# Two-layer token block: delta-rule mixing, cross-attention, feed-forward, latent attention, projection

A Trainium2 kernel in Tile, and a series of changes to it. Each change is traced through the code, then its result is given.

The kernel streams weight units from DRAM through `raw` buffers, splits each into a high part `whi` on the scalar engine and a remainder `wlo` on the vector engine, and multiplies them with activations that are split the same way. `jobB` gathers a 128-feature output for 256 tokens in one PSUM bank, while `jobA` gathers two 128-token halves in two banks. Each finished bank is handed to a post-processing generator, and `stream` advances all generators in `step` once after every unit. Activations live in the shared slot tags `s`, `h` and `c`, and at most four matmul banks are live. The framework orders engines and DMA queues by tracking which instruction reads and writes each tile, so a read waits for a write only if that write was emitted before it.

## The inputs

The reference program's inputs, by name, type and shape:

~~~text
x: float32 [1, 256, 2048]
mem: float32 [1, 256, 2048]
mix_norm: float32 [1, 2048]
w_mix_in: float32 [1, 2048, 7184]
gdn_conv: float32 [1, 4, 3072]
gdn_a_log: float32 [1, 8]
gdn_dt_bias: float32 [1, 8]
gdn_out_norm: float32 [1, 128]
sc_conv: float32 [1, 3, 1024]
w_mix_out: float32 [1, 2048, 2048]
xattn_norm: float32 [1, 2048]
mem_norm: float32 [1, 2048]
w_xq: float32 [1, 2048, 2048]
w_xk: float32 [1, 2048, 2048]
w_xv: float32 [1, 2048, 2048]
w_xo: float32 [1, 2048, 2048]
ffn_norm: float32 [1, 2048]
w_ffn_up: float32 [1, 2048, 11264]
ffn_conv: float32 [1, 3, 11264]
w_ffn_down: float32 [1, 5632, 2048]
final_norm: float32 [2048]
positions_2: int32 [1, 256]
g_pre_2: float32 [1, 2048]
w_in_2: float32 [1, 2048, 6472]
g_q_latent_2: float32 [1, 768]
w_uq_2: float32 [1, 768, 1536]
g_kv_latent_2: float32 [1, 512]
w_ukv_2: float32 [1, 512, 2048]
b_forget_2: float32 [1, 8]
w_out_2: float32 [1, 2048, 2048]
g_post_2: float32 [1, 2048]
~~~

## The kernel

This version passes the check below. Parts that the changes do not touch are left out, as marked.

~~~python
import math
from contextlib import ExitStack
import numpy as np
import concourse.bass as bass
import concourse.tile as tile
from concourse import mybir
F32 = mybir.dt.float32
F32R = mybir.dt.float32r
I32 = mybir.dt.int32
AF = mybir.ActivationFunctionType
ALU = mybir.AluOpType
AX = mybir.AxisListType
PSUM = bass.MemoryType.PSUM
MUL, ADD, SUB, MAXI, MINI = ALU.mult, ALU.add, ALU.subtract, ALU.max, ALU.min
P = 128
TOK = 256
D = 2048
KD = D // P
EPS = 1e-6
DFF = 5632
NFF = DFF // P
BIG = 1.0e30
_C = {}
_n = 0
for _name, _w in (
    ("mix", 16), ("xat", 16), ("memn", 16), ("ffn", 16), ("fin", 16), ("pre", 16),
    ("gconv", 96), ("sconv", 24), ("fconv", 264), ("gout", 1), ("gq", 6), ("gkv", 4),
    ("alog", 8), ("dtb", 8), ("bf", 8), ("invf", 1), ("sign", 1), ("hpi", 1),
):
    _C[_name] = (_n, _w)
    _n += _w
NCOL = _n
LEVELS = (16, 32, 64)
NMAT = 4 + len(LEVELS) + 2
MEM_AT = 100
WARM = 5
SECTIONS = ((0, 16), (16, 32), (32, 44))
class Ev:
    def __init__(self):
        self.ok = False
class XT(Ev):
    def __init__(self, b=None):
        super().__init__()
        if b is not None:
            self.make(b)
    def make(self, b):
        self.t = b.S("x", dt=F32R)
        self.hi = self.t[:, 0:TOK]
        self.lo = self.t[:, TOK : 2 * TOK]
class Job(list):
    def __init__(self):
        super().__init__()
        self.st = {"joined": False}
    def join(self):
        self.st["joined"] = len(self) == 2
        return self
class Half:
    def __init__(self, b, n):
        self.b, self.sl, self.ok = b, {}, [False] * n
    def __getitem__(self, i):
        if i // 2 not in self.sl:
            self.sl[i // 2] = self.b.S("hf")
        return self.sl[i // 2][:, (i % 2) * TOK : (i % 2 + 1) * TOK]
    def slab(self, j):
        self[2 * j]
        return self.sl[j]
def fl(ap):
    return ap.bitcast(F32)
def r3(ap, n):
    return ap.rearrange("p (a b) -> p a b", a=n)
def bc(col, n):
    return col.unsqueeze(2).to_broadcast([P, col.shape[1], n])
def bcm(mat, n):
    return mat.unsqueeze(1).to_broadcast([P, n, mat.shape[1]])
def block_rows(d):
    return bass.AP(tensor=d.tensor, offset=0, ap=[[P, P], [P * P + P, 4], [1, P]])
def block_diag(d):
    return bass.AP(tensor=d.tensor, offset=0, ap=[[16 * P + 16, 32], [P, 16], [1, 16]])
class Builder:
    LOOK_HI = 3
    LOOK_LO = 2
    NRAW = 8
    def __init__(self, ctx, tc, A):
        self.tc, self.nc, self.A = tc, tc.nc, A
        nc = self.nc
        self.V, self.AC, self.G, self.T = nc.vector, nc.scalar, nc.gpsimd, nc.tensor
        self.cp = ctx.enter_context(tc.tile_pool(name="cp", bufs=1))
        self.wp = ctx.enter_context(tc.tile_pool(name="wp", bufs=1))
        self.sp = ctx.enter_context(tc.tile_pool(name="sp", bufs=1))
        self.mp = ctx.enter_context(tc.tile_pool(name="mp", bufs=4, space=PSUM))
        self.dp = ctx.enter_context(tc.tile_pool(name="dp", bufs=1, space=bass.MemoryType.DRAM))
        self.qp = ctx.enter_context(tc.tile_pool(name="qp", bufs=4, space=PSUM))
        self.n = 0
        self.gens, self.fresh, self.posts = [], [], []
        self.psfree, self.mmlive = 4, 0
    def _t(self, pool, w, tag, bufs, nm, dt):
        self.n += 1
        return pool.tile([P, w], dt, tag=tag, bufs=bufs, name=f"{nm}{self.n}")
    def S(self, nm, dt=F32):
        return self._t(self.sp, 512, "s", 55, nm, dt)
    def H(self, nm):
        return self._t(self.sp, TOK, "h", 18, nm, F32)
    def Cc(self, nm):
        return self._t(self.sp, 16, "c", 40, nm, F32)
    def ps(self):
        assert self.psfree > 0
        self.psfree -= 1
        return self._t(self.qp, 512, "q", 4, "ps", F32)
    def psdone(self, n=1):
        self.psfree += n
    def pre(self):
        while not self.pres:
            yield
        return self.pres.pop(0)
    def col(self, name, i=0, n=1):
        o = _C[name][0] + i
        return self.cst[:, o : o + n]
    def add(self, gen):
        self.fresh.append(gen)
    def step(self):
        for g in list(self.gens):
            try:
                next(g)
            except StopIteration:
                self.gens.remove(g)
        self.gens += self.fresh
        self.fresh = []
    def need(self, ev):
        n = 0
        while not ev.ok:
            self.run_posts()
            self.step()
            n += 1
            assert n < 300, "work that never gets ready"
    def run_posts(self):
        while self.posts and all(e.ok for e in self.posts[0][0]):
            _, g = self.posts.pop(0)
            try:
                next(g)
                self.fresh.append(g)
            except StopIteration:
                pass
    def unit(self, src, F, mm, post=None):
        return (src, F, mm, post)
    def mmbank(self):
        n = 0
        while self.mmlive >= 4:
            self.run_posts()
            if self.mmlive >= 4:
                self.step()
            n += 1
            assert n < 300, "no bank gets free"
        self.mmlive += 1
        return self._t(self.mp, 512, "m", 4, "mm", F32)
    def rel(self):
        self.mmlive -= 1
    def highs(self, ps, hi, j0, xs, k0, n, first):
        for j in range(n):
            x = xs[k0 + j]
            self.need(x)
            self.T.matmul(ps, hi[:, (j0 + j) * P : (j0 + j + 1) * P], x.t, start=first and j == 0, stop=False)
    def lows(self, ps, lo, j0, xs, k0, n):
        for j in range(n):
            self.T.matmul(ps[:, 0:TOK], lo[:, (j0 + j) * P : (j0 + j + 1) * P], xs[k0 + j].hi,
                          start=False, stop=False)
    def blocks(self, ps, hi, lo, j0, xs, k0, n, first, last, held=()):
        m = n - 1 if last else n
        self.highs(ps, hi, j0, xs, k0, m, first)
        if last:
            self.need(xs[k0 + m])
        for h in held:
            self.lows(ps, *h)
        self.lows(ps, lo, j0, xs, k0, n)
        if last:
            self.T.matmul(ps, hi[:, (j0 + m) * P : (j0 + m + 1) * P], xs[k0 + m].t, start=first and m == 0, stop=True)
    def merge(self, ps, out):
        t = self.H("mg")
        self.AC.copy(t, ps[:, TOK:])
        yield
        self.V.tensor_tensor(out, ps[:, 0:TOK], t, ADD)
        self.rel()
    def times(self, ps, out, R):
        t = self.H("ms")
        yield from self.merge(ps, t)
        while not R.ok:
            yield
        dst = out
        if not isinstance(out, bass.AP):
            dst = yield from out
        self.V.tensor_tensor(dst, t, R.b, MUL)
        return dst
    def scaled_pre(self, ps, R):
        pre = []
        def get():
            pre.append((yield from self.pre()))
            return pre[0][:, 4:]
        yield from self.times(ps, get(), R)
        return pre[0]
    def jobB(self, w, ui, parts, xs, post, srcs=None):
        units, k0 = Job(), 0
        st = units.st
        K = sum(parts)
        for i, nk in enumerate(parts):
            def mm(hi, lo, k0=k0, nk=nk):
                if k0 == 0:
                    st["ps"] = self.mmbank()
                    if st["joined"]:
                        self.highs(st["ps"], hi, 0, xs, 0, nk, True)
                        st["held"] = [(lo, 0, xs, 0, nk)]
                        return
                self.blocks(st["ps"], hi, lo, 0, xs, k0, nk, k0 == 0, k0 + nk == K, st.pop("held", ()))
            last = i == len(parts) - 1
            pf = (lambda: [((), post(st["ps"]))]) if last else None
            src = self.A[w][ui + i] if srcs is None else srcs[i]
            units.append(self.unit(src, nk * P, mm, pf))
            k0 += nk
        return units
    def jobB_pair(self, w, ui, nk, xs, posts):
        st = {}
        def mm(hi, lo):
            for n in range(2):
                st[n] = self.mmbank()
                self.blocks(st[n], hi, lo, n * nk, xs, 0, nk, True, True)
        pf = lambda: [((), posts[n](st[n])) for n in range(2)]
        return [self.unit(self.A[w][ui], 2 * nk * P, mm, pf)]
    def jobA(self, w, ui, K, xs, post, ready=(), early=None):
        st, units, held = {}, [], []
        n = K // 2
        def half(hi, lo, i, t):
            for j in range(2):
                k = 2 * i + j
                x = xs[k]
                self.need(x)
                c, s, ps = slice(j * 512, (j + 1) * 512), slice(t * P, (t + 1) * P), st["ps"][t]
                self.T.matmul(ps, x.hi[:, s], hi[:, c], start=k == 0, stop=False)
                self.T.matmul(ps, x.hi[:, s], lo[:, c], start=False, stop=False)
                self.T.matmul(ps, x.lo[:, s], hi[:, c], start=False, stop=k == K - 1)
        for i in range(n):
            def mm(hi, lo, i=i):
                if i == 0:
                    st["ps"] = [self.mmbank(), self.mmbank()]
                half(hi, lo, i, 0)
                held.append((hi, lo, i))
                if early and n - 1 > i >= n - self.LOOK_LO - 2:
                    return
                if early and i == n - 1:
                    for _ in early(st["ps"][0]):
                        pass
                while held:
                    half(*held.pop(0), 1)
            last = i == n - 1
            pf = (lambda: [(ready, post(st["ps"]))]) if last else None
            units.append(self.unit(self.A[w][ui + i], 1024, mm, pf))
        return units
    @staticmethod
    def skew(jobs, m):
        out = []
        for i in range(max(len(j) for j in jobs[:m])):
            for j in jobs[:m]:
                if i < len(j):
                    out.append(j[i])
        for j in jobs[m:]:
            out += j.join()
        return out
    def load(self, i):
        if i < len(self.units):
            src, F = self.units[i][:2]
            r = self._t(self.wp, 1024, "raw", self.NRAW, "raw", F32)
            self.nc.sync.dma_start(r[:, 0:F], src[:, 0:F])
            self.raw[i] = r
    def split_hi(self, i):
        if i < len(self.units):
            F = self.units[i][1]
            hi = self._t(self.wp, 1024, "whi", self.LOOK_HI + 1, "whi", F32R)
            self.AC.copy(hi[:, 0:F], self.raw[i][:, 0:F])
            self.whi[i] = hi
    def split_lo(self, i):
        if i < len(self.units):
            F = self.units[i][1]
            lo = self._t(self.wp, 1024, "wlo", self.LOOK_LO + 2, "wlo", F32R)
            self.V.tensor_tensor(lo[:, 0:F], self.raw.pop(i)[:, 0:F], fl(self.whi[i][:, 0:F]), SUB)
            self.wlo[i] = lo
            self.load(i + self.NRAW)
    def stream(self, units, hooks):
        for i in range(len(self.whi), self.LOOK_HI):
            self.split_hi(i)
        for i in range(len(self.wlo), self.LOOK_LO):
            self.split_lo(i)
        for i, u in enumerate(units):
            self.split_hi(i + self.LOOK_HI)
            self.split_lo(i + self.LOOK_LO)
            for h in hooks.get(id(u), ()):
                h()
            u[2](self.whi.pop(i), self.wlo.pop(i))
            if u[3] is not None:
                self.posts += u[3]()
            self.run_posts()
            self.step()
        while self.posts or self.gens or self.fresh:
            self.run_posts()
            self.step()
    def split(self, src, x, s=slice(0, TOK)):
        self.AC.copy(x.hi[:, s], src)
        self.V.tensor_tensor(x.lo[:, s], src, fl(x.hi[:, s]), SUB)
    def rsq(self, v, w):
        y, q = self.Cc("ry")[:, 0:w], self.Cc("rq")[:, 0:w]
        self.AC.activation(y, v, AF.Sqrt)
        yield
        self.V.reciprocal(y, y)
        self.V.tensor_tensor(q, y, y, MUL)
        self.V.scalar_tensor_tensor(q, q, -0.5, v, MUL, MUL)
        self.V.scalar_tensor_tensor(y, q, 1.5, y, ADD, MUL)
        return y
    def split_tile(self, src):
        hi, lo = self.S("th", dt=F32R), self.S("tl", dt=F32R)
        self.AC.copy(hi, src)
        self.V.tensor_tensor(lo, src, fl(hi), SUB)
        return hi, lo
    def mm3(self, ps, a, b, first, last):
        self.T.matmul(ps, a[0], b[0], start=first, stop=False)
        self.T.matmul(ps, a[0], b[1], start=False, stop=False)
        self.T.matmul(ps, a[1], b[0], start=False, stop=last)
# ... lines 323 to 334 left out
    def spread(self, cols, n):
# ... lines 336 to 345 left out
        return ps
    def g_rms(self, R, acc, width):
        ps = yield from self.sums([acc])
        yield
        v = self.Cc("v")[:, 0:2]
        self.V.tensor_scalar(v, ps[:, 0:2], 1.0 / width, EPS, MUL, ADD)
        self.psdone()
        R.c = yield from self.rsq(v, 2)
        ps = yield from self.spread(R.c, 2)
        yield
        R.b = self.H("rb")
        self.AC.copy(R.b, ps[:, 0:TOK])
        self.psdone()
        R.ok = True
    def prep(self, src, gain, x, acc, first):
        self.AC.activation(x.hi, src, AF.Identity, scale=gain)
        if first:
# ... lines 363 to 369 left out
        x.ok = True
    def conv(self, pre, taps, K):
        t = self.H("cv")
        o = 4 - (K - 1)
# ... lines 374 to 380 left out
    def constants(self):
        nc, A = self.nc, self.A
        self.cst = self.cp.tile([P, NCOL], F32, name="cst")
        self.mats = self.cp.tile([P, NMAT * P], F32, name="mats")
        self.neg = self.cp.tile([P, 3 * P], F32, name="neg")
        self.mixg = self.cp.tile([P, KD], F32, name="mixg")
        nc.scalar.dma_start(self.mixg, A["cst"][:, 0:KD])
        m = lambda i: self.mats[:, i * P : (i + 1) * P]
        self.ident, self.ones, self.upper, self.causal = m(0), m(1), m(2), m(3)
        self.lev = [m(4 + i) for i in range(len(LEVELS))]
        self.eye16 = self.mats[:, (NMAT - 2) * P :]
        self.pres = [self.cp.tile([P, 4 + TOK], F32, name=f"pre{i}") for i in range(4)]
        for p in self.pres:
            self.G.memset(p[:, 0:4], 0.0)
    def late_constants(self):
        self.nc.sync.dma_start(self.mats, self.A["mats"])
        self.nc.sync.dma_start(self.cst, self.A["cst"])
    def bias(self):
        for i in (0, 2):
            self.G.tensor_copy(self.neg[:, i * P : (i + 1) * P], self.causal)
        self.G.memset(self.neg[:, P : 2 * P], 0.0)
    def first_x(self):
        nc = self.nc
        self.xs = [XT(self) for _ in range(KD)]
        raws = [self.S("xr") for _ in range(8)]
        def get(j, q):
            q.dma_start(raws[j], self.A["xT"][:, j * 512 : (j + 1) * 512])
        get(0, nc.sync)
        get(1, nc.scalar)
        self.load(0)
        get(3, nc.scalar)
        get(2, nc.sync)
        warm = self.Cc("warm")
        self.V.memset(warm, 0.0)
        self.AC.activation(warm, warm, AF.Identity)
        z = self.zero = self.S("zero")
        self.V.memset(z, 0.0)
        ps = self.ps()
        for _ in range(WARM):
            self.T.matmul(ps[:, 0:TOK], z[:, 0:P], z[:, 0:TOK], start=True, stop=True)
        self.psdone()
        self.load(1)
        for j in (4, 5):
            get(j, nc.sync)
        self.load(2)
        for j in (6, 7):
            get(j, nc.sync)
        for i in range(3, self.NRAW):
            self.load(i)
            if i == 4:
                self.late_constants()
        src = [raws[k // 2][:, (k % 2) * TOK : (k % 2 + 1) * TOK] for k in range(KD)]
        for k in range(KD):
            g, x = self.mixg[:, k : k + 1], self.xs[k]
            self.AC.activation(x.hi, src[k], AF.Identity, scale=g)
            self.V.scalar_tensor_tensor(x.lo, src[k], g, fl(x.hi), MUL, SUB)
            x.ok = True
            if k in (1, 7, 9):
                self.split_hi((1, 7, 9).index(k))
            if k in (7, 9):
                self.split_lo((7, 9).index(k))
        self.add(self.g_first(raws))
    def g_first(self, raws):
        sqs = []
        yield
        for j in range(8):
            sqs.append(self.S("sq"))
            self.AC.activation(sqs[j], raws[j], AF.Square)
            if 0 < j < 4:
                self.G.tensor_tensor(sqs[0], sqs[0], sqs[j], ADD)
            if j > 4:
                self.V.tensor_tensor(sqs[4], sqs[4], sqs[j], ADD)
            yield
        acc = sqs[0]
        self.G.tensor_tensor(acc, acc, sqs[4], ADD)
        self.bias()
        yield
        yield
        acc = [acc[:, i * TOK : (i + 1) * TOK] for i in range(2)]
        yield from self.g_rms(self.r_mix, acc, D)
        self.r2_mix = self.H("r2")
        self.G.tensor_tensor(self.r2_mix, self.r_mix.b, self.r_mix.b, MUL)
    def softplus(self, z, w):
        m, n, y, e = (self.Cc("sp")[:, 0:w] for _ in range(4))
        V = self.V
        V.tensor_scalar(m, z, 0.0, None, MAXI)
        V.scalar_tensor_tensor(n, z, -1.0, z, MUL, MINI)
        self.AC.activation(y, n, AF.Exp)
        yield
        V.tensor_scalar(n, y, 1.0, None, ADD)
        V.tensor_scalar(e, n, -1.0, None, ADD)
        V.tensor_tensor(e, y, e, SUB)
        self.AC.activation(y, n, AF.Ln)
        V.tensor_tensor(m, m, e, ADD)
        yield
        V.tensor_tensor(m, m, y, ADD)
        return m
    def p_ba(self, ps):
        V, AC = self.V, self.AC
# ... lines 480 to 516 left out
        G = self.gG
# ... lines 518 to 538 left out
    def p_qkv(self, j, h, dst):
        def post(ps):
            pre = yield from self.scaled_pre(ps, self.r_mix)
            t = yield from self.conv(pre, self.col("gconv", j * 4, 4), 4)
            yield
            self.AC.activation(dst[h], t, AF.Silu)
            dst.ok[h] = True
        return post
    def p_z(self, dst, h):
        def post(ps):
            t = self.H("z")
            yield from self.times(ps, t, self.r_mix)
            yield
            self.AC.activation(dst[h], t, AF.Silu)
            dst.ok[h] = True
        return post
    def g_gdn(self, g, t, done, base):
        V, AC, G, T = self.V, self.AC, self.G, self.T
# ... lines 557 to 562 left out
        gs = slice(t * 8 + g * 4, t * 8 + g * 4 + 4)
        def get(n=1):
            while self.psfree < n:
                yield
            return [self.ps() for _ in range(n)]
        while not (self.gates.ok and all(kT.ok) and all(qT.ok)):
            yield
        E = self.dec[g, t]
# ... lines 571 to 627 left out
        L = self.S("L")
# ... lines 629 to 635 left out
        X = self.S("X")
# ... lines 637 to 640 left out
        for s in range(len(LEVELS)):
# ... lines 642 to 646 left out
            Y = self.S("Y")
# ... lines 648 to 656 left out
            if s + 2 < len(LEVELS):
                L = self.S("L")
# ... lines 659 to 758 left out
        for h in h4:
            x = self.y[g * 4 + h]
            V.tensor_tensor(x.lo[:, hs], y[:, c(h)], fl(x.hi[:, hs]), SUB)
        done.append(t)
        if len(done) == 2:
            for h in h4:
                self.y[g * 4 + h].ok = True
    def g_base(self, base):
        V = self.V
# ... lines 768 to 772 left out
        yield
        spent = 0
        for i in range(1, 16):
            p = base.tmp[0:64, 0 : i * i].rearrange("p (c j) -> p c j", c=i)
            V.tensor_tensor(p, z[:, i, 0:i].unsqueeze(1).to_broadcast([64, i, i]),
                            w[:, 0:i, 0:i].rearrange("p j c -> p c j"), MUL)
            V.tensor_reduce(w[:, i, 0:i], p, AX.X, ADD, negate=True)
            spent += 2 * i * i + 240
            if spent > 1300:
                spent = 0
                yield
        base.ok = True
    def g_groups(self):
        zero = self.zero
        self.dA = [self.dp.tile([4 * P + 4, P], F32, name=f"dA{t}") for t in range(2)]
        self.dX = [self.dp.tile([4 * P + 4, P], F32, name=f"dX{t}") for t in range(2)]
        yield
        for t in range(2):
            self.nc.sync.dma_start(block_rows(self.dX[t]), r3(zero, 4))
        zero = self.zero = None
        for g in range(2):
            done, base = [], Ev()
            base.n, base.z, base.w, base.tmp = 0, self.H("bz"), self.H("bw"), self.H("bt")
            for h in range(4):
                self.y[g * 4 + h] = XT(self)
            live = [self.g_gdn(g, 0, done, base), self.g_gdn(g, 1, done, base), self.g_base(base)]
            while live:
                for x in list(live):
                    try:
                        next(x)
                    except StopIteration:
                        live.remove(x)
                yield
    def p_sc(self, kind, f):
        def post_c(ps):
            self.scc[f] = self.H("scc")
            yield from self.merge(ps, self.scc[f])
        def post_h(ps):
            t = self.H("sch")
            yield from self.merge(ps, t)
            pre = yield from self.pre()
            self.V.tensor_tensor(t, t, self.scc[f], MUL)
            yield
            self.G.tensor_tensor(pre[:, 4:], t, self.r2_mix, MUL)
            yield
            t = yield from self.conv(pre, self.col("sconv", f * 3, 3), 3)
            self.scv[f] = t
        def post_b(ps):
            b = self.H("scb")
            yield from self.times(ps, b, self.r_mix)
            while f not in self.scv:
                yield
            self.V.tensor_tensor(b, b, self.scv[f], MUL)
            x = self.y[8 + f] = XT(self)
            self.AC.copy(x.hi, b)
            yield
            self.V.tensor_tensor(x.lo, b, fl(x.hi), SUB)
            x.ok = True
        return {"c": post_c, "h": post_h, "b": post_b}[kind]
    def g_mem(self):
        acc = self.H("macc")
        rs = {}
        def load(j):
            rs[j] = self.S("mr")
            self.nc.sync.dma_start(rs[j], self.A["memT"][:, j * 512 : (j + 1) * 512])
        load(0)
        yield
        load(1)
        yield
        for j in range(8):
            r = rs.pop(j)
            two = []
            for i in range(2):
                k = 2 * j + i
                self.xm[k] = XT(self)
                s = r[:, i * TOK : (i + 1) * TOK]
                two.append(self.prep(s, self.col("memn", k), self.xm[k], acc, k == 0))
                next(two[i])
            if j + 2 < 8:
                load(j + 2)
            yield
            for g in two:
                yield from g
            yield
        yield from self.g_rms(self.r_mem, acc, D)
    def p_scaled(self, dst, n, R):
        def post(ps):
            def get():
                return dst[n]
                yield
            yield from self.times(ps, get(), R)
            dst.ok[n] = True
            return
            yield
        return post
    def p_query(self, x):
        def post(ps):
            t = self.H("xq")
            yield from self.merge(ps, t)
            x.make(self)
            self.AC.copy(x.hi, t)
            yield
            self.V.tensor_tensor(x.lo, t, fl(x.hi), SUB)
            x.ok = True
        return post
    def p_plain(self, dst, n):
        def post(ps):
            yield from self.merge(ps, dst[n])
            dst.ok[n] = True
        return post
    def p_values(self, dst, n, R):
        def post(ps):
            for t in range(2):
                v = dst[t, n] = self.S("val")
                self.AC.activation(v, ps[t], AF.Identity, scale=R.c[:, t : t + 1])
                self.rel()
            return
            yield
        return post
    def p_resid(self, n, xs, gain, acc, after=None):
        def post(ps):
            r = self.res[n]
            self.V.tensor_tensor(r, ps[:, TOK:], r, ADD)
            self.V.tensor_tensor(r, ps[:, 0:TOK], r, ADD)
            self.rel()
            xs[n] = XT(self)
            yield from self.prep(r, self.col(gain, n), xs[n], acc, n == 0)
            if n == KD - 1:
                yield
                yield from after()
        return post
    def g_xhead(self, h):
        V, AC, T = self.V, self.AC, self.T
        Q = self.xq[h]
# ... lines 907 to 968 left out
        def post(ps):
            pre = yield from self.scaled_pre(ps, self.r_f)
            t = yield from self.conv(pre, self.col("fconv", i * 3, 3), 3)
            yield
            self.AC.activation(t, t, AF.Silu)
            self.fg[i] = t
        return post
    def p_up(self, i):
        def post(ps):
            pre = yield from self.scaled_pre(ps, self.r_f)
            t = yield from self.conv(pre, self.col("fconv", (NFF + i) * 3, 3), 3)
            while i not in self.fg:
                yield
            self.V.tensor_tensor(t, t, self.fg[i], MUL)
            x = self.u[i]
            self.AC.copy(x.hi, t)
            yield
            self.V.tensor_tensor(x.lo, t, fl(x.hi), SUB)
            x.ok = True
        return post
    def p_down(self, n, last):
        def post(ps):
            r = self.res[n]
            self.V.tensor_tensor(r, ps[:, TOK:], r, ADD)
            self.V.tensor_tensor(r, ps[:, 0:TOK], r, ADD)
            self.rel()
            if not last:
                return
            x = self.x2[n] = XT(self)
            gf, g12 = self.col("fin", n), self.g12[:, n : n + 1]
            self.AC.activation(x.hi, r, AF.Identity, scale=g12)
            first = n == 0
            s1, s2 = (self.acc1, self.acc2) if first else (self.H("s1"), self.H("s2"))
            self.AC.activation(s1, r, AF.Square)
            self.AC.activation(s2, r, AF.Square, scale=gf)
            yield
            self.V.scalar_tensor_tensor(x.lo, r, g12, fl(x.hi), MUL, SUB)
            x.ok = True
            if not first:
                self.G.tensor_tensor(self.acc1, self.acc1, s1, ADD)
                self.G.tensor_tensor(self.acc2, self.acc2, s2, ADD)
            self.G.tensor_scalar(r, r, gf, None, MUL)
            if n == KD - 1:
                yield
                yield from self.g_two_norms()
        return post
    def g_two_norms(self):
        V = self.V
# ... lines 1017 to 1038 left out
    def g_turn(self):
        dma = self.nc.sync.dma_start
        d = self.dp.tile([D, TOK], F32, name="turn")
# ... lines 1042 to 1054 left out
        for t in range(2):
            for n in range(4):
# ... lines 1057 to 1062 left out
                yield
    def p_lat(self, n, count, xs, gain, acc, R, width):
        def post(ps):
            z = self.H("lat")
            yield from self.merge(ps, z)
            x = xs[n] = XT(self)
            g = self.col(gain, n)
            self.AC.activation(x.hi, z, AF.Identity, scale=g)
            sq = acc if n == 0 else self.H("lsq")
            self.AC.activation(sq, z, AF.Square)
            if n:
                self.G.tensor_tensor(acc, acc, sq, ADD)
            yield
            self.V.scalar_tensor_tensor(x.lo, z, g, fl(x.hi), MUL, SUB)
            x.ok = True
            if n == count - 1:
                while not self.rr.ok:
                    yield
                q = yield from self.sums([acc])
                yield
                v = self.Cc("lv")[:, 0:2]
                self.V.scalar_tensor_tensor(v, q[:, 0:2], 1.0 / width, self.epsv2, MUL, ADD)
                self.psdone()
                R.c = yield from self.rsq(v, 2)
                q = yield from self.spread(R.c, 2)
                yield
                R.b = self.H("lrb")
                self.AC.copy(R.b, q[:, 0:TOK])
                self.psdone()
                R.ok = True
        return post
    def g_rope_tables(self):
        V, AC = self.V, self.AC
        pi_ = self._t(self.sp, TOK, "h", 18, "pos", I32)
        self.nc.sync.dma_start(pi_, self.A["pos"])
        yield
        a, n, tab = self.H("ang"), self.H("nn"), self.S("tab")
        V.tensor_copy(a, pi_)
        V.tensor_scalar(a, a, self.col("invf"), None, MUL)
        magic = 12582912.0
        V.tensor_scalar(n, a, 1.0 / (2 * math.pi), magic, MUL, ADD)
        V.tensor_scalar(n, n, -magic, None, ADD)
        yield
        c1 = 6.28125
        c2 = float(np.float32(np.floor((2 * math.pi - c1) * 2 ** 22) / 2 ** 22))
        c3 = float(np.float32(2 * math.pi - c1 - c2))
        for c in (c1, c2, c3):
            V.scalar_tensor_tensor(a, n, -c, a, MUL, ADD)
        V.tensor_scalar(a, a, 3.1415925, -3.1415925, MINI, MAXI)
        yield
        self.sin, self.cos = tab[:, 0:TOK], tab[:, TOK:]
        AC.activation(self.sin, a, AF.Sin, scale=self.col("sign"))
        V.scalar_tensor_tensor(n, a, -1.0, a, MUL, MAXI)
        AC.activation(self.cos, n, AF.Sin, scale=-1.0, bias=self.col("hpi"))
        self.tab.ok = True
# ... lines 1118 to 1132 left out
    def p_rf(self, ps):
        V = self.V
# ... lines 1135 to 1165 left out
        def post(ps):
            r, q, z = self.H("qr"), self.H("qq"), [self.qr[2 * j + i] for i in range(2)]
            for i in range(2):
                self.G.memset(z[i][64 - 64 * i : 128 - 64 * i], 0.0)
            yield from self.merge(ps, r)
            yield
            yield from self.rope(r, q, [z[i][64 * i : 64 * i + 64] for i in range(2)])
            for i in range(2):
                self.qr.ok[2 * j + i] = True
        return post
    def g_head(self, score, vals, hcol, out, i, mla):
        V, AC, T = self.V, self.AC, self.T
# ... lines 1178 to 1233 left out
        out.ok[hcol] = True
    def g_chain(self, gens):
        for g in gens:
            yield from g
# ... lines 1238 to 1261 left out
        def post(ps):
            g = self.H("og")
            yield from self.times(ps, g, self.rr)
            yield
            self.AC.activation(g, g, AF.Silu)
            while not self.oat.ok[i]:
                yield
            self.V.tensor_tensor(g, g, self.oat[i], MUL)
            x = self.y2[i]
            self.AC.copy(x.hi, g)
            yield
            self.V.tensor_tensor(x.lo, g, fl(x.hi), SUB)
            x.ok = True
        return post
    def p_last(self, n):
        def post(ps):
            if n == 0:
                self.ss = self.Cc("ss")
            for t in range(2):
                self.last_part(ps[t], t, n)
            if n == 2:
                warm = self.Cc("warm")
                self.AC.activation(warm[:, 0:1], self.ones[:, 0:1], AF.Sqrt)
            return
            yield
        return post
    def last_part(self, ps, t, n):
        o = self.og[t, n] = self.S("o")
        sq = self.S("sq")
        self.AC.activation(sq, ps, AF.Square, accum_out=self.ss[:, 4 * t + n : 4 * t + n + 1])
        self.V.tensor_tensor(o, ps, self.gpost[n], MUL)
        self.rel()
    def g_out(self, ps, t):
        V, AC, G = self.V, self.AC, self.G
        self.last_part(ps, t, 3)
        v = self.Cc("v")[:, 0:1]
        V.tensor_reduce(v, self.ss[:, 4 * t : 4 * t + 4], AX.X, ADD)
        V.tensor_scalar(v, v, 1.0 / D, EPS, MUL, ADD)
        r = yield from self.rsq(v, 1)
        for m in range(4):
            o, x = self.og[t, m], self.xt[t, m]
            V.scalar_tensor_tensor(o, o, r, x, MUL, ADD)
            q = self.nc.scalar if m % 2 and t else self.nc.sync
            q.dma_start(self.A["out"][t * P : (t + 1) * P, m * 512 : (m + 1) * 512], o)
    @staticmethod
    def order(gd, zz, sc):
        return gd[0:12] + zz[0:4] + sc[0:6] + gd[12:24] + zz[4:8] + sc[6:]
    def build(self):
        A = self.A
        self.constants()
        keep = self.cp.tile([P, 96], F32, name="keep")
        self.keep = keep[:, 0:16]
        self.gb, self.gG, self.gE, self.gD = (keep[:, 16 * i : 16 * i + 16] for i in range(1, 5))
        self.cum = keep[:, 80:96]
        self.scaled = False
        self.gates, self.r_mix, self.r_mem, self.r_x, self.r_f, self.rr = (Ev() for _ in range(6))
        self.F_q, self.F_kv, self.tab, self.kr_ev, self.cum_ev = Ev(), Ev(), Ev(), Ev(), Ev()
        self.xt = {}
        self.state, self.scc, self.scv, self.fg = {}, {}, {}, {}
        self.qT, self.kT, self.vT, self.zT = ([Half(self, 4) for _ in range(2)] for _ in range(4))
        units, hooks = [], {}
        def at(u, f):
            hooks.setdefault(id(u), []).append(f)
        class Lazy(dict):
            def __init__(s, b):
                super().__init__()
                s.b = b
# ... lines 1329 to 1336 left out
        self.y, self.xm = Lazy(self), Lazy(self)
        self.raw = {}
        h8 = (8, 8)
        W = "w_mix_in"
# ... lines 1341 to 1343 left out
        for g in range(2):
            for j, dst in ((8, self.kT), (0, self.qT), (16, self.vT)):
                for h in range(4):
                    gd.append(mi(j + 4 * g + h, self.p_qkv(j + 4 * g + h, h, dst[g])))
        for g in range(2):
            for h in range(4):
                zz.append(mi(24 + 4 * g + h, self.p_z(self.zT[g], h)))
        for f in range(8):
            for j, kind in ((41, "c"), (49, "h"), (33, "b")):
                sc.append(mi(j + f, self.p_sc(kind, f)))
        first = [mi(32, self.p_ba)] + self.order(gd, zz, sc)
        first = self.skew(first, 3)
        at(first[2], lambda: self.add(self.g_groups()))
        at(first[MEM_AT], lambda: self.add(self.g_mem()))
        units += first
        self.xk, self.xv, self.xo = Half(self, 16), {}, Lazy(self)
        rmem = (self.r_mem,)
        units += self.skew([self.jobB("w_xk", 2 * n, h8, self.xm, self.p_scaled(self.xk, n, self.r_mem))
                            for n in range(16)], 3)
        for n in range(4):
            units += self.jobA("w_xv", 8 * n, 16, self.xm, self.p_values(self.xv, n, self.r_mem), rmem)
        self.res = Half(self, 16)
        self.x1, self.x3, self.x2 = Lazy(self), Lazy(self), Lazy(self)
        def load_res():
            for j in range(8):
                self.nc.sync.dma_start(self.res.slab(j), A["xT"][:, j * 512 : (j + 1) * 512])
        def after_x():
            yield from self.g_rms(self.r_x, self.acc_x, D)
            self.rs_x = self.keep[:, 8:10]
            self.V.tensor_scalar(self.rs_x, self.r_x.c, 512.0 ** -0.5, None, MUL)
        def after_f():
            yield from self.g_rms(self.r_f, self.acc_f, D)
        def resid(n, xs, gain, accname, after):
            def post(ps):
                if n == 0:
                    setattr(self, accname, self.H(accname))
                yield from self.p_resid(n, xs, gain, getattr(self, accname), after)(ps)
            return post
        jobs = [self.jobB("w_mix_out", 2 * n, h8, self.y, resid(n, self.x1, "xat", "acc_x", after_x))
# ... lines 1383 to 1401 left out
        for si, (a, b) in enumerate(SECTIONS):
            jobs = []
            for i in range(a, b):
                def mk(i=i):
                    self.u[i] = XT(self)
# ... lines 1407 to 1412 left out
            class Sec:
                def __init__(s, a):
                    s.a = a
                def __getitem__(s, k):
                    return self.u[s.a + k]
# ... lines 1418 to 1427 left out
        W = "w_in_2"
        rr = (self.rr,)
        kvl, ql = Lazy(self), Lazy(self)
        def lat(n, count, xs, gain, name, R, width):
            def post(ps):
                if n == 0:
                    setattr(self, name, self.H(name))
                yield from self.p_lat(n, count, xs, gain, getattr(self, name), R, width)(ps)
            return post
# ... lines 1437 to 1443 left out
        def mk_kr():
            self.kr = self.H("kr")
        at(jrf[0], mk_kr)
        j2 += [pj(27 + n, self.p_scaled(self.fk, n, self.rr)) for n in range(8)]
        units += self.skew(j2, 3)
        rkv = (self.F_kv,)
        for n in range(4):
# ... lines 1451 to 1460 left out
        def mla():
            hs = [self.g_head(self.mla_score(h), self.mv, h, self.oat, h, True) for h in range(8)]
            self.add(self.g_chain(hs[0::2]))
            self.add(self.g_chain(hs[1::2]))
        at(fq[0][0], mla)
        for j in fq:
            units += j.join()
        for n in range(2):
            units += self.jobA("w_fv", 8 * n, 16, self.x2, self.p_values(self.fvv, n, self.rr), rr)
        self.y2 = {}
        def mk_y(i):
            def f():
                self.y2[i] = XT(self)
            return f
        gates = [pj(11 + n if n < 8 else 27 + n, self.p_outgate(n)) for n in range(16)]
        def fox():
            hs = [self.g_head(self.fox_score(h), self.fvv, 8 + h, self.oat, h, False) for h in range(8)]
            self.add(self.g_chain(hs[0::2]))
            self.add(self.g_chain(hs[1::2]))
        at(units[-6], fox)
        for n, j in enumerate(gates):
            at(j[1], mk_y(n))
            units += j.join()
        self.og, self.gpost = {}, []
        def load_gpost():
            for n in range(4):
                g = self.S("gp")
                self.nc.sync.dma_start(g, A["gpost"][:, n * 512 : (n + 1) * 512])
                self.gpost.append(g)
        at(gates[12][0], load_gpost)
        for n in range(3):
            units += self.jobA("w_out_2", 8 * n, 16, self.y2, self.p_last(n))
        units += self.jobA("w_out_2", 24, 16, self.y2, lambda ps: self.g_out(ps[1], 1),
                           early=lambda ps: self.g_out(ps, 0))
        self.units = units
        self.whi, self.wlo = {}, {}
        self.first_x()
        self.xs_l[:] = self.xs
        self.xs = None
        self.g12 = self.cp.tile([P, 16], F32, name="g12")
        self.V.tensor_tensor(self.g12, self.col("fin", 0, 16), self.col("pre", 0, 16), MUL)
        self.stream(units, hooks)
    def p_down_(self, n, last):
        def post(ps):
            if last and n == 0:
                self.acc1, self.acc2 = self.H("a1"), self.H("a2")
            yield from self.p_down(n, last)(ps)
        return post
def emit(tc, A):
    with ExitStack() as ctx:
        b = Builder(ctx, tc, A)
        with tc.manual_schedule():
            b.build()
def _colmajor(v, n):
    return np.ascontiguousarray(np.asarray(v, np.float32).reshape(n, P).T)
def _b(w):
    w = np.asarray(w)
    K, N = w.shape
# ... lines 1519 to 1522 left out
def _a(w):
    w = np.asarray(w)
    K, N = w.shape
    t = w.reshape(K // P // 2, 2, P, N // 512, 512).transpose(3, 0, 2, 1, 4)
    return np.ascontiguousarray(t).reshape(-1, P, 1024)
# ... lines 1528 to 1533 left out
    def put(name, a):
        s, w = _C[name]
        c[:, s : s + w] = a
# ... lines 1537 to 1598 left out
def kernel(**inputs):
# ... lines 1600 to 1603 left out
    A = {k: nc.dram_tensor(k, v.shape, mybir.dt.from_np(v.dtype), kind="ExternalInput").ap()
         for k, v in arrays.items()}
    A["out"] = nc.dram_tensor("out", (TOK, D), F32, kind="ExternalOutput").ap()
# ... lines 1607 to 1611 left out
~~~

## The check

Each version is built for the chip and then run in the instruction-level simulator with its race detector on. The run must end, and the outputs must be finite and agree with the reference within bounds. A version can fail by a data race (a PSUM bank conflict among them), a semaphore race, a deadlock, NaN or inf, wrong values, a read of memory that it has not written, or a refusal by the build. The simulator fills memory that was never written with NaN and refuses most reads of bytes that still belong to an earlier tile. Tile gives a tile its slot at its first write; tiles of one tag take their slots in the order in which the code first writes them, while other ready work may be reordered; a deadlock over slots is found when the kernel is built.

## Change 1, to the kernel above

~~~diff
--- before.py
+++ after.py
@@ -33,7 +33,7 @@
 LEVELS = (16, 32, 64)
 NMAT = 4 + len(LEVELS) + 2
 MEM_AT = 100
-WARM = 5
+WARM = 6
 SECTIONS = ((0, 16), (16, 32), (32, 44))
 class Ev:
     def __init__(self):
@@ -47,6 +47,13 @@
         self.t = b.S("x", dt=F32R)
         self.hi = self.t[:, 0:TOK]
         self.lo = self.t[:, TOK : 2 * TOK]
+class Meter:
+    COST = {"scalar_tensor_tensor": 0.5, "tensor_tensor": 0.45, "tensor_reduce": 0.4, "activation": 0.45, "copy": 0.45}
+    def __init__(self, eng):
+        self.eng, self.spent = eng, 0.0
+    def __getattr__(self, name):
+        self.spent += self.COST.get(name, 0.2)
+        return getattr(self.eng, name)
 class Job(list):
     def __init__(self):
         super().__init__()
@@ -77,13 +84,14 @@
 def block_diag(d):
     return bass.AP(tensor=d.tensor, offset=0, ap=[[16 * P + 16, 32], [P, 16], [1, 16]])
 class Builder:
+    SPARE = (1.55, 1.7)
     LOOK_HI = 3
     LOOK_LO = 2
-    NRAW = 8
+    NRAW = 7
     def __init__(self, ctx, tc, A):
         self.tc, self.nc, self.A = tc, tc.nc, A
         nc = self.nc
-        self.V, self.AC, self.G, self.T = nc.vector, nc.scalar, nc.gpsimd, nc.tensor
+        self.V, self.AC, self.G, self.T = Meter(nc.vector), Meter(nc.scalar), nc.gpsimd, nc.tensor
         self.cp = ctx.enter_context(tc.tile_pool(name="cp", bufs=1))
         self.wp = ctx.enter_context(tc.tile_pool(name="wp", bufs=1))
         self.sp = ctx.enter_context(tc.tile_pool(name="sp", bufs=1))
@@ -92,6 +100,7 @@
         self.qp = ctx.enter_context(tc.tile_pool(name="qp", bufs=4, space=PSUM))
         self.n = 0
         self.gens, self.fresh, self.posts = [], [], []
+        self.left = [0.0, 0.0]
         self.psfree, self.mmlive = 4, 0
     def _t(self, pool, w, tag, bufs, nm, dt):
         self.n += 1
@@ -99,7 +108,7 @@
     def S(self, nm, dt=F32):
         return self._t(self.sp, 512, "s", 55, nm, dt)
     def H(self, nm):
-        return self._t(self.sp, TOK, "h", 18, nm, F32)
+        return self._t(self.sp, TOK, "h", 22, nm, F32)
     def Cc(self, nm):
         return self._t(self.sp, 16, "c", 40, nm, F32)
     def ps(self):
@@ -118,13 +127,22 @@
     def add(self, gen):
         self.fresh.append(gen)
     def step(self):
-        for g in list(self.gens):
+        m = (self.V, self.AC)
+        for i in range(2):
+            self.left[i] = min(self.left[i] + self.SPARE[i], self.SPARE[i])
+        now, self.fresh = self.fresh + self.gens, []
+        new = now[: len(now) - len(self.gens)]
+        self.gens += new
+        for g in now:
+            for i in range(2):
+                self.left[i] -= m[i].spent
+                m[i].spent = 0.0
+            if min(self.left) <= 0:
+                return
             try:
                 next(g)
             except StopIteration:
                 self.gens.remove(g)
-        self.gens += self.fresh
-        self.fresh = []
     def need(self, ev):
         n = 0
         while not ev.ok:
@@ -272,13 +290,16 @@
         if i < len(self.units):
             F = self.units[i][1]
             hi = self._t(self.wp, 1024, "whi", self.LOOK_HI + 1, "whi", F32R)
-            self.AC.copy(hi[:, 0:F], self.raw[i][:, 0:F])
+            self.nc.scalar.copy(hi[:, 0:F], self.raw[i][:, 0:F])
             self.whi[i] = hi
-    def split_lo(self, i):
+    def split_lo(self, i, parts=1):
         if i < len(self.units):
             F = self.units[i][1]
+            cuts = [(j * F // parts, (j + 1) * F // parts) for j in range(parts)]
             lo = self._t(self.wp, 1024, "wlo", self.LOOK_LO + 2, "wlo", F32R)
-            self.V.tensor_tensor(lo[:, 0:F], self.raw.pop(i)[:, 0:F], fl(self.whi[i][:, 0:F]), SUB)
+            r, h = self.raw.pop(i), fl(self.whi[i])
+            for c in cuts:
+                self.nc.vector.tensor_tensor(lo[:, c[0] : c[1]], r[:, c[0] : c[1]], h[:, c[0] : c[1]], SUB)
             self.wlo[i] = lo
             self.load(i + self.NRAW)
     def stream(self, units, hooks):
@@ -405,11 +426,10 @@
         raws = [self.S("xr") for _ in range(8)]
         def get(j, q):
             q.dma_start(raws[j], self.A["xT"][:, j * 512 : (j + 1) * 512])
-        get(0, nc.sync)
-        get(1, nc.scalar)
         self.load(0)
-        get(3, nc.scalar)
-        get(2, nc.sync)
+        get(0, nc.scalar)
+        for j in (1, 2, 3):
+            get(j, nc.sync)
         warm = self.Cc("warm")
         self.V.memset(warm, 0.0)
         self.AC.activation(warm, warm, AF.Identity)
@@ -432,13 +452,17 @@
         src = [raws[k // 2][:, (k % 2) * TOK : (k % 2 + 1) * TOK] for k in range(KD)]
         for k in range(KD):
             g, x = self.mixg[:, k : k + 1], self.xs[k]
-            self.AC.activation(x.hi, src[k], AF.Identity, scale=g)
+            if k == 0:
+                self.split_hi(0)
+            if k in (2, 3):
+                self.V.tensor_scalar(x.hi, src[k], g, None, MUL)
+            else:
+                self.AC.activation(x.hi, src[k], AF.Identity, scale=g)
             self.V.scalar_tensor_tensor(x.lo, src[k], g, fl(x.hi), MUL, SUB)
             x.ok = True
-            if k in (1, 7, 9):
-                self.split_hi((1, 7, 9).index(k))
             if k in (7, 9):
-                self.split_lo((7, 9).index(k))
+                self.split_hi((7, 9).index(k) + 1)
+                self.split_lo((7, 9).index(k), 2 if k == 7 else 1)
         self.add(self.g_first(raws))
     def g_first(self, raws):
         sqs = []
@@ -458,6 +482,7 @@
         yield
         acc = [acc[:, i * TOK : (i + 1) * TOK] for i in range(2)]
         yield from self.g_rms(self.r_mix, acc, D)
+        self.V.tensor_tensor(self.g12, self.col("fin", 0, 16), self.col("pre", 0, 16), MUL)
         self.r2_mix = self.H("r2")
         self.G.tensor_tensor(self.r2_mix, self.r_mix.b, self.r_mix.b, MUL)
     def softplus(self, z, w):
@@ -1093,7 +1118,7 @@
         return post
     def g_rope_tables(self):
         V, AC = self.V, self.AC
-        pi_ = self._t(self.sp, TOK, "h", 18, "pos", I32)
+        pi_ = self._t(self.sp, TOK, "h", 22, "pos", I32)
         self.nc.sync.dma_start(pi_, self.A["pos"])
         yield
         a, n, tab = self.H("ang"), self.H("nn"), self.S("tab")
@@ -1498,7 +1523,6 @@
         self.xs_l[:] = self.xs
         self.xs = None
         self.g12 = self.cp.tile([P, 16], F32, name="g12")
-        self.V.tensor_tensor(self.g12, self.col("fin", 0, 16), self.col("pre", 0, 16), MUL)
         self.stream(units, hooks)
     def p_down_(self, n, last):
         def post(ps):
~~~

The change meters vector and scalar work so that `step` can return early, runs fresh generators first, gives one `raw` buffer's space to four more `h` slots, and reorders the opening loads and splits. Two things are to be checked: whether `post_c`'s merge has written `scc[f]` before `post_h` multiplies by it, and whether generators passed over by `step` still advance within the limits of `need` and `mmbank`.

`post_c` stores `self.scc[f] = self.H("scc")` and enters `merge`, whose first `next` emits `self.AC.copy(t, ps[:, TOK:])` and stops at `yield`. The tile is written only by the following `self.V.tensor_tensor(out, ...)`. `post_h` does not wait for it.

`step` now serves `self.fresh + self.gens`. A `g_base` slice for `i` = 1 to 5 charges 5 × (0.45 + 0.4) = 4.25. Let `g_groups` be the last generator served in a step and spend only that, and let c's last unit follow. The step after it refills the vector account to 1.55, then subtracts the slice: 1.55 - 4.25 = -2.70. It returns at once and leaves `post_c` at the tail of `gens`. The step after h's first unit holds -1.15 and returns at once too. After h's last unit the account is 0.40, and fresh `post_h` goes first: it merges, takes a `pre` and emits `self.V.tensor_tensor(t, t, self.scc[f], MUL)` ahead of the only write of `scc`.

For `need` and `mmbank`, 300 calls add up to 465 to the vector account, so a generator is only delayed while the slices ahead of it cost less than that. The read of `scc[f]` still meets bytes of another tile, on a chip as well.

Verdict: it reads memory that it has not written, or goes out of bounds.

Result: the version read memory that it had not written, or went out of bounds.

~~~text
RuntimeError: Attempt to read data for sbuf tensor scc533_2631 (id: 489) accessed memory that's potentially conflicting with
  - ms413_2014 (line 107, 
~~~

## Change 2, to the kernel above

~~~diff
--- before.py
+++ after.py
@@ -431,30 +431,25 @@
                 self.late_constants()
         src = [raws[k // 2][:, (k % 2) * TOK : (k % 2 + 1) * TOK] for k in range(KD)]
         for k in range(KD):
-            g, x = self.mixg[:, k : k + 1], self.xs[k]
+            g, x = self.col("mix", k), self.xs[k]
             self.AC.activation(x.hi, src[k], AF.Identity, scale=g)
             self.V.scalar_tensor_tensor(x.lo, src[k], g, fl(x.hi), MUL, SUB)
             x.ok = True
-            if k in (1, 7, 9):
-                self.split_hi((1, 7, 9).index(k))
-            if k in (7, 9):
-                self.split_lo((7, 9).index(k))
+            if k in (1, 5, 7):
+                self.split_hi((1, 5, 7).index(k))
+            if k in (3, 7):
+                self.split_lo(k // 4)
         self.add(self.g_first(raws))
     def g_first(self, raws):
-        sqs = []
-        yield
-        for j in range(8):
-            sqs.append(self.S("sq"))
-            self.AC.activation(sqs[j], raws[j], AF.Square)
-            if 0 < j < 4:
-                self.G.tensor_tensor(sqs[0], sqs[0], sqs[j], ADD)
-            if j > 4:
-                self.V.tensor_tensor(sqs[4], sqs[4], sqs[j], ADD)
-            yield
-        acc = sqs[0]
-        self.G.tensor_tensor(acc, acc, sqs[4], ADD)
+        acc = self.S("acc")
+        self.AC.activation(acc, raws[0], AF.Square)
+        for j in range(1, 8):
+            sq = self.S("sq")
+            self.AC.activation(sq, raws[j], AF.Square)
+            self.G.tensor_tensor(acc, acc, sq, ADD)
+            if j % 3 == 1:
+                yield
         self.bias()
-        yield
         yield
         acc = [acc[:, i * TOK : (i + 1) * TOK] for i in range(2)]
         yield from self.g_rms(self.r_mix, acc, D)
~~~

The change takes the opening gains from `cst` instead of `mixg`, moves the first weight splits earlier, and sums the squares in `g_first` into one `acc` on GPSIMD. Two things are to be checked: whether the `cst` load issued by `late_constants` precedes every read of `col("mix", k)` without a circular wait, and whether `acc` holds all eight squares, within the `s` slots, when `g_rms` reads it.

`first_x` gives the sync queue six `xr` loads and `load(0)` to `load(4)` around them, then `late_constants` appends `mats` and `cst`. `raw` has `NRAW = 8` slots and the first eight loads fill them, so no DMA up to `cst` waits for a slot or for the scalar engine. The `for k in range(KD)` loop is emitted after all of these, so each `scale=g` depends on the `cst` load. `load(8)` comes only from `split_lo(0)` at `k == 3`, and `split_hi(0)` at `k == 1` precedes it. No wait closes on itself, and `_C["mix"]` starts at column 0, the columns `mixg` copies.

In `g_first`, `acc` takes the square of `raws[0]`, and `j` from 1 to 7 each add one `sq`: eight squares of 512 columns, all 16 blocks. `g_rms` follows the loop. In `s`, 16 `XT`, 8 `xr`, `zero`, `acc` and all seven `sq` make 33, or 37 with four `XT` from `g_groups`, against 55. The slabs of `p_qkv` and `p_z` come only after `R.ok`.

Verdict: it passes the check.

Result: the version passed the check.

## Change 3, to the kernel above

~~~diff
--- before.py
+++ after.py
@@ -1300,9 +1300,13 @@
         r = yield from self.rsq(v, 1)
         for m in range(4):
             o, x = self.og[t, m], self.xt[t, m]
-            V.scalar_tensor_tensor(o, o, r, x, MUL, ADD)
-            q = self.nc.scalar if m % 2 and t else self.nc.sync
-            q.dma_start(self.A["out"][t * P : (t + 1) * P, m * 512 : (m + 1) * 512], o)
+            if m == 1:
+                AC.activation(o, o, AF.Identity, scale=r)
+                G.tensor_tensor(o, o, x, ADD)
+            else:
+                V.scalar_tensor_tensor(o, o, r, x, MUL, ADD)
+        for m in (0, 2, 1, 3):
+            self.nc.sync.dma_start(self.A["out"][t * P : (t + 1) * P, m * 512 : (m + 1) * 512], self.og[t, m])
     @staticmethod
     def order(gd, zz, sc):
         return gd[0:12] + zz[0:4] + sc[0:6] + gd[12:24] + zz[4:8] + sc[6:]
@@ -1464,7 +1468,7 @@
             self.add(self.g_chain(hs[1::2]))
         at(fq[0][0], mla)
         for j in fq:
-            units += j.join()
+            units += j
         for n in range(2):
             units += self.jobA("w_fv", 8 * n, 16, self.x2, self.p_values(self.fvv, n, self.rr), rr)
         self.y2 = {}
@@ -1480,7 +1484,7 @@
         at(units[-6], fox)
         for n, j in enumerate(gates):
             at(j[1], mk_y(n))
-            units += j.join()
+            units += j
         self.og, self.gpost = {}, []
         def load_gpost():
             for n in range(4):
~~~

The change computes one output quarter in `g_out` on the scalar engine and GPSIMD, issues all output DMAs from the sync queue after the loop, and stops joining the `fq` and `gates` jobs. Two things are to be checked: whether `og[t, 1]` holds the scaled value plus `xt[t, 1]` before its DMA reads it, and whether each unjoined job accumulates every high and low product exactly once.

`last_part` leaves `ps` times `self.gpost[n]` in `og[t, n]`, here with `n` = 1. For `m == 1`, `AC.activation(o, o, AF.Identity, scale=r)` multiplies it by the per-partition column `r`, and `G.tensor_tensor(o, o, x, ADD)` adds `xt[t, 1]`. `o` comes from `self.S`, and the eight 512-column `xt` tiles would fill all eight PSUM banks, so both operate on SBUF tiles. The output loop comes after, so the DMA of `og[t, 1]` is emitted after the GPSIMD write and depends on it, as the add depends on the activation. The order `(0, 2, 1, 3)` covers each quarter once, in disjoint columns.

`join` exists only on `Job`, which `jobB` builds, and it sets `joined` only for two units. Without it, `mm` at `k0 == 0` takes a bank and falls through to `blocks` with an empty `held`. The first unit issues its `nk` highs, with `start` on the first, then its `nk` lows. The second issues `nk - 1` highs, `nk` lows and the remaining high with `stop=True`. Every block thus enters once in each kind, and `lo` is consumed inside its own unit. The bank count and the unit count that `units[-6]` relies on stay the same.

Verdict: it passes the check.

Result: the version passed the check.

## Change 4, to the kernel above

~~~diff
--- before.py
+++ after.py
@@ -204,11 +204,7 @@
             def mm(hi, lo, k0=k0, nk=nk):
                 if k0 == 0:
                     st["ps"] = self.mmbank()
-                    if st["joined"]:
-                        self.highs(st["ps"], hi, 0, xs, 0, nk, True)
-                        st["held"] = [(lo, 0, xs, 0, nk)]
-                        return
-                self.blocks(st["ps"], hi, lo, 0, xs, k0, nk, k0 == 0, k0 + nk == K, st.pop("held", ()))
+                self.blocks(st["ps"], hi, lo, 0, xs, k0, nk, k0 == 0, k0 + nk == K)
             last = i == len(parts) - 1
             pf = (lambda: [((), post(st["ps"]))]) if last else None
             src = self.A[w][ui + i] if srcs is None else srcs[i]
@@ -241,7 +237,7 @@
                     st["ps"] = [self.mmbank(), self.mmbank()]
                 half(hi, lo, i, 0)
                 held.append((hi, lo, i))
-                if early and n - 1 > i >= n - self.LOOK_LO - 2:
+                if early and n - 1 > i >= n - self.LOOK_LO - 1:
                     return
                 if early and i == n - 1:
                     for _ in early(st["ps"][0]):
~~~

The change removes the joined path from `jobB`, so each unit issues its low products itself, and makes `jobA` with `early` defer its second half for one unit fewer. Two things are to be checked: whether each `jobB` bank receives every high and low product once with correct `start` and `stop` flags, and whether the entries in `held` keep their `whi` and `wlo` slots until `half` consumes them.

In `jobB` every unit now calls `blocks`. With `h8 = (8, 8)`, unit 0 has `first` true and `last` false: 8 highs, `start` on `j == 0`, then 8 lows. Unit 1 has `m = 7`: 7 highs, 8 lows, and the eighth high with `stop=True`. That is 16 highs and 16 lows, each once. The opening high spans all 512 columns of `x.t`. The PSUM page of the Trainium skill says that a group's first matmul clears the written bits of its whole 2 KiB bank, so nothing older is added.

In `jobA`, `n` is 8 and `LOOK_LO` is 2, so `early` defers `i` = 5 and 6. Unit 4 drains itself, and unit 7 drains 5, 6 and 7 in order. Bank 1 therefore starts at `k == 0` and stops at `k == 15`. This is the last job, so `split_hi` emits nothing after unit 4 and `split_lo` nothing after unit 5. The `held` entries occupy three of four `whi` slots and three of four `wlo` slots, and no later split asks for one before `half` has read them.

Verdict: it passes the check.

Result: the version passed the check.
